# A change to a kernel

A Trainium2 kernel in raw Bass. Each change is traced through the code before it is run; then its result is given, and at the end why.

## The inputs

From the reference program:

~~~python
D_MODEL = 1024
BATCH = 1
SEQ = 256
DEPTH = 1
CHUNK = 64
EPS = 1e-6
ROPE_THETA = 10000.0
A_HEADS = 8
A_DK = 64
A_DV = 64
CONV_K = 4
B_HEADS = 8
B_KV_HEADS = 2
B_HD = 64
IDX_HEADS = 8
IDX_HD = 64
TOPK_MAX = 256
N_GROUPS = 4
EXPERTS_PER_GROUP = 4
N_EXPERTS = N_GROUPS * EXPERTS_PER_GROUP
TOPK_IN_GROUP = 2
D_EXPERT = 256
A_QK_W = A_HEADS * A_DK
A_V_W = A_HEADS * A_DV
B_Q_W = B_HEADS * B_HD
B_KV_W = B_KV_HEADS * B_HD
CONV_W = 2 * A_QK_W + A_V_W
IN_SPLITS = (
    ("a_q", A_QK_W), ("a_k", A_QK_W), ("a_v", A_V_W), ("a_z", A_V_W),
    ("a_beta", A_HEADS), ("a_alpha", A_HEADS),
    ("b_q", B_Q_W), ("b_k", B_KV_W), ("b_v", B_KV_W),
    ("i_q", IDX_HEADS * IDX_HD), ("i_k", IDX_HD), ("i_w", IDX_HEADS),
    ("gate_a", D_MODEL), ("gate_b", D_MODEL),
)
D_IN = sum(n for _, n in IN_SPLITS)
PLE_DIM = 256
HG_HEADS = 4
HG_DK = 128
HG_DV = 128
HG_KW = HG_HEADS * HG_DK
HG_VW = HG_HEADS * HG_DV
HG_CHUNK = 64
FOX_HEADS = 8
FOX_DH = 64
FOX_BLOCK = 128
def setup_inputs(seed=0):
    out = dict(first_inputs(seed))
    for name, value in second_inputs(seed + 1).items():
        if name != "x":
            out[name + "_2"] = value
    return out
def setup_inputs(seed=0):
    import zlib
    import numpy as np
    out = dict(_drawn_inputs(seed))
    spreads = {}
    factors = {'b_gate': 7.952,
     'a_norm_g': 3.815,
     'norm2_g': 2.89,
     'b_router_expert': 4.98,
     'norm_mix_g_2': 5.257,
     'hg_lb_logits_2': 8.0,
     'hg_onorm_g_2': 8.0,
     'fox_q_norm_g_2': 8.0,
     'fox_k_norm_g_2': 8.0,
     'norm_ffn_g_2': 15.409,
     'norm_ple_g_2': 200.0,
     'w_ple_gate_2': 23.808,
     'p_2': 8.0,
     'w_ple_proj_2': 8.0}
    for name, (base, spread) in spreads.items():
        noise = np.random.default_rng([zlib.crc32(name.encode()), seed]).standard_normal(out[name].shape)
        drawn = base * np.exp(spread * noise) if base else spread * noise
        out[name] = jnp.asarray(drawn.astype(out[name].dtype))
    for name, factor in factors.items():
        out[name] = (out[name] * factor).astype(out[name].dtype)
    return out
~~~

## The kernel

This version passes the check below. Parts that the changes do not touch are left out, as marked.

~~~python
from contextlib import ExitStack
import concourse.bass as bass
from concourse import mybir
F32 = mybir.dt.float32
F32R = mybir.dt.float32r
BF16 = mybir.dt.bfloat16
I32 = mybir.dt.int32
ALU = mybir.AluOpType
ACT = mybir.ActivationFunctionType
X = mybir.AxisListType.X
P = 128
S = 256
NT = S // P
DM = 1024
KD = DM // P
EPS = 1e-6
BIG = 1e30
# ... lines 18 to 23 stand in the diff
TOK_BLK = 470
N_TOK_BLK = TOK_W // TOK_BLK
HEADS, HD = 8, 64
KV_HEADS = 2
TOPK = 64
# ... lines 29 to 40 left out
CH = 2048
RAW = 4
SPL = 3
# ... lines 44 to 46 left out
R_N1, R_N2, R_NMIX, R_NFFN, R_NPLE, R_BG, R_CONV, R_LB, R_FIN, R_ALL = 0, 8, 16, 24, 32, 40, 56, 104, 112, 120
C_FIN, C_ALOG, C_DT, C_ANORM, C_RB, C_ONORM, C_FB, C_QN, C_KN, C_ALL = (
    0, 1024, 1032, 1040, 1104, 1124, 1252, 1260, 1324, 1388)
def two_block_program(nc, x, positions, norm1_g, w_in, b_gate, conv_w, a_log, dt_bias, a_norm_g,
# ... lines 51 to 57 left out
    with ctx:
# ... lines 59 to 63 left out
        def rows_by(w, cols):
            return w[:, cols].rearrange("(k p) n -> p k n", p=P)
        def half_rows(w, half, cols):
            return w[half * 512:(half + 1) * 512, cols].rearrange("(k p) n -> p k n", p=P)
        def add(src, shape=None):
# ... lines 69 to 75 stand in the diff
        PROJ = [[add(rows_by(w[0], slice(512 * c, 512 * c + 512))) for c in range(2)]
                for w in (w_proj_a, w_proj_b)]
        def by_half(w):
            by_k = [[add(half_rows(w, k, slice(512 * c, 512 * c + 512))) for c in range(2)] for k in range(2)]
            return [[by_k[k][c] for k in range(2)] for c in range(2)]
# ... lines 81 to 84 left out
        EXP = [[None] * 3 for _ in range(N_EXP)]
# ... lines 86 to 88 left out
        def down_chunk(s):
            EXP[s][2] = add(expert(w_exp_down, s, "(k p) n -> p k n"), (D_EXP // P, DM))
        EXP[0][0] = add(first_rows(0, 0), (KD // 2, D_EXP))
        FIRST = EXP[0][0]
        add(first_rows(0, 1), (KD // 2, D_EXP))
        EXP[0][1] = add(expert(w_exp_up, 0, "(p k) n -> p k n"), (KD, D_EXP))
        for s in range(1, N_EXP):
            EXP[s][0] = add(expert(w_exp_gate, s, "(p k) n -> p k n"), (KD, D_EXP))
            EXP[s][1] = add(expert(w_exp_up, s, "(p k) n -> p k n"), (KD, D_EXP))
            down_chunk(s - 1)
        down_chunk(N_EXP - 1)
        HGQF = [add(rows_by(wi2, slice(256 * c, 256 * c + 256))) for c in range(4)]
        TOK2 = [[add(half_rows(wi2, k, slice(TOK0_2 + 512 * b, TOK0_2 + 512 * (b + 1))))
                 for k in range(2)] for b in range(5)]
        GATE2 = [add(rows_by(wi2, slice(GATE0_2 + 256 * c, GATE0_2 + 256 * c + 256)))
                 for c in range(8)]
        PROJ2 = [[None, None] for _ in range(2)]
        for c in range(2):
            for j, w in enumerate((w_branch_a_2, w_branch_b_2)):
                PROJ2[j][c] = add(rows_by(w[0], slice(512 * c, 512 * c + 512)))
        OUT2 = by_half(w_out_2[0])
        FFN = [[None] * 3 for _ in range(FF_PAIRS)]
        for e in range(FF_PAIRS + 1):
            if e < FF_PAIRS:
                FFN[e][0] = add(rows_by(w_ffn_gate_2[0], slice(256 * e, 256 * e + 256)))
                FFN[e][1] = add(rows_by(w_ffn_up_2[0], slice(256 * e, 256 * e + 256)))
            if e >= 1:
                FFN[e - 1][2] = add(w_ffn_down_2[0, 256 * (e - 1):256 * e, :]
                                    .rearrange("(k p) n -> p k n", p=P))
        PLEP = add(rows_by(w_ple_proj_2[0], slice(0, DM)))
        PLEG = [[add(half_rows(w_ple_gate_2[0], k, slice(512 * c, 512 * c + 512)))
# ... lines 120 to 123 left out
        w_hi = sb("w_hi", [P, SPL, CH], F32R)
        w_lo = sb("w_lo", [P, SPL, CH], F32R)
        x_tok = sb("x_tok", [P, NT, DM])
        h_hi = sb("h_hi", [P, KD, S], F32R)
        h_lo = sb("h_lo", [P, KD, S], F32R)
        o_hi = sb("o_hi", [P, 8, S], F32R)
        o_lo = sb("o_lo", [P, 8, S], F32R)
        rt_hi = sb("rt_hi", [P, KD, 28], F32R)
        rt_lo = sb("rt_lo", [P, KD, 28], F32R)
        rt_raw = sb("rt_raw", [P, KD, 28])
        ident = sb("ident", [P, P])
        upto = sb("upto", [P, P])
        after = sb("after", [P, P])
# ... lines 137 to 141 left out
        chan = sb("chan", [P, R_ALL])
# ... lines 143 to 152 left out
        ps = ctx.enter_context(nc.psum_tensor("ps", [P, 8 * 512], F32))
        def bank(b, n=1):
            return ps[:, 512 * b:512 * (b + n)]
# ... lines 156 to 169 left out
        def mid(ap, n):
            return ap.unsqueeze(1).broadcast_to([ap.shape[0], n, ap.shape[1]])
        def last(ap, n):
            return ap.unsqueeze(len(ap.shape)).broadcast_to(list(ap.shape) + [n])
        def split3(ap, a):
            return ap.rearrange("p (a b) -> p a b", a=a)
        def split4(ap, a, b):
            return ap.rearrange("p (a b c) -> p a b c", a=a, b=b)
        xn = view(0, NT, DM)
# ... lines 179 to 181 left out
        z_t = view(3760, 12, S + 3)
# ... lines 183 to 217 left out
        root_rep, root_diag = view(20700, S), view(20956, NT, P)
        z2 = view(0, NT, TOK_W2)
        hq, hk, hb, hd, he = (view(5136 + 1024 * n, 8, P) for n in range(5))
# ... lines 221 to 237 left out
        ssq, rms, rstd = small[:, 0:2], small[:, 2:4], small[:, 4:6]
# ... lines 239 to 268 left out
        w_high, w_ready, w_used = sem("w_high"), sem("w_ready"), sem("w_used")
        s_x1 = sem("x_second_tile_loaded")
# ... lines 271 to 277 left out
        s_sq, s_ms, s_rt_n, s_xn, s_xt, s_hhi, s_h = (sem(n) for n in (
# ... lines 279 to 305 left out
        s_scaled, s_gate_sc, s_ple_half = (sem(n) for n in (
# ... lines 307 to 336 left out
        def at_chunk(c):
            return c // 2, slice(CHUNK * (c % 2), CHUNK * (c % 2) + CHUNK)
        def by_keys(j):
            if j < 2:
                return 0, slice(j, 8, 2)
            h0 = (j - 2) % 2 + 4 * ((j - 2) // 2)
            return 1, slice(h0, h0 + 3, 2)
        def heads_of(j):
            return list(range(8))[by_keys(j)[1]]
        PROJ_BANK = (((6, 2), (4, 0)), ((0, 2), (4, 6)))
        def key_bank(t, h):
            return (h % 2, h // 2) if t == 0 else (2 + h % 2 + 2 * (h // 4), (h % 4) // 2)
        block = ctx.enter_context(nc.Block())
        @block.sync
# ... lines 351 to 357 stand in the diff
                             (R_NFFN, norm_ffn_g_2), (R_NPLE, norm_ple_g_2), (R_BG, b_gate)):
                    n = v.shape[1] // P
                    sp.dma_start(rows[r:r + n, :], v[0].rearrange("(r p) -> r p", p=P)).then_inc(s_rows, 16)
                sp.dma_start(rows[R_CONV:R_CONV + 48, :],
                             conv_w[0].rearrange("k (c p) -> (k c) p", p=P)).then_inc(s_rows, 16)
                sp.dma_start(rows[R_LB:R_LB + 8, :],
                             hg_lb_logits_2.rearrange("k (c p) -> (k c) p", p=P)).then_inc(s_rows, 16)
                sp.dma_start(rows[R_FIN:R_FIN + 8, :],
                             final_norm_g.rearrange("(r p) -> r p", p=P)).then_inc(s_rows, 16)
            def repeated_rows():
                for c, v in ((C_FIN, final_norm_g.unsqueeze(0)), (C_ALOG, a_log), (C_DT, dt_bias),
                             (C_ANORM, a_norm_g), (C_RB, b_router_group), (C_RB + 4, b_router_expert),
                             (C_ONORM, hg_onorm_g_2), (C_FB, fox_f_bias_2), (C_QN, fox_q_norm_g_2),
                             (C_KN, fox_k_norm_g_2)):
                    n = v.shape[1]
                    sp.dma_start(rep[:, c:c + n], v.broadcast_to([P, n])).then_inc(s_rep, 16)
# ... lines 374 to 380 stand in the diff
                    sp.dma_start(rt_raw[:, :, 0:4], w_router_group[0].rearrange("(k p) n -> p k n", p=P)).then_inc(s_rt, 16)
                    sp.dma_start(rt_raw[:, :, 4:20], w_router_expert[0].rearrange("(k p) n -> p k n", p=P)).then_inc(s_rt, 16)
                    sp.dma_start(rt_raw[:, :, 20:28],
                                  wi2[:, TOK0_2 + Z2_F:GATE0_2].rearrange("(k p) n -> p k n", p=P)).then_inc(s_rt, 16)
                    sp.dma_start(gain_p[:, :], norm2_g[0].rearrange("(p k) -> p k", p=P)).then_inc(s_rt, 16)
                if i == FIRST:
                    sp.wait_ge(s_order, 1)
                for pos in range(N_GROUPS):
                    if i == EXP[PER_GROUP * pos][0]:
                        group[pos] = sp.value_load(order_i[0:1, pos:pos + 1], min_val=0, max_val=N_EXP - PER_GROUP)
                if FIRST <= i <= EXP[N_EXP - 1][2]:
                    src = src(group)
                if i >= RAW:
                    sp.wait_ge(w_ready, i - RAW + 1)
                dst = raw[:, slot, 0:kt * n].rearrange("p (k n) -> p k n", k=kt)
                sp.dma_start(dst, src).then_inc(w_in_sem[slot], 16)
            for c in range(2):
                for t in range(NT):
                    cols = slice(512 * c, 512 * c + 512)
                    sp.wait_ge(s_result, 2 * c + t + 1)
                    sp.dma_start(out[0][P * t:P * t + P, cols], res[:, t, cols]).then_inc(s_out, 16)
            sp.wait_ge(s_out, 64)
        @block.gpsimd
        def _(pool):
            n_pool = [0]
            def step(ins):
                n_pool[0] += 1
                ins.then_inc(s_pool, 1)
                pool.wait_ge(s_pool, n_pool[0])
            step(pool.memset(ident[:, :], 0.0))
            pool.affine_select(out=ident[:, :], in_=ident[:, :], compare_op=ALU.not_equal,
# ... lines 412 to 414 left out
            pool.tensor_copy(ident_bf[:, :], ident[:, :]).then_inc(s_const, 1)
# ... lines 416 to 423 left out
            for n, s in enumerate(LEVELS):
# ... lines 425 to 435 left out
            for c in range(2):
# ... lines 437 to 439 left out
                pool.tensor_copy(ident_c[rows_c], ident[rows_c, rows_c]).then_inc(s_const, 1)
# ... lines 441 to 443 left out
            for n in range(1, len(C_LEVELS)):
                for t in range(NT):
                    if n >= 3:
                        pool.wait_ge(s_prod_ps, 2 * (n - 3) + t + 1)
                    pool.tensor_tensor(lev[n % 2][:, t], a_t[:, t], mid(lvl_c[:, n, :], HEADS),
                                       ALU.mult).then_inc(s_lev, 1)
            pool.wait_ge(s_rrep, 1)
            for c in range(8):
                pool.wait_ge(s_gate_ev2, c + 1)
                g = gate2[:, 2 * c:2 * c + 2, :]
                pool.tensor_tensor(g, g, mid(root_rep, 2), ALU.mult).then_inc(s_gate_sc, 1)
        @block.scalar
        def _(act):
            n_act, split_at = [0], [0]
            def step(ins):
                n_act[0] += 1
                ins.then_inc(s_act, 1)
                act.wait_ge(s_act, n_act[0])
            def ahead(i, end=N_CH):
                while split_at[0] < min(i + SPL, end):
                    j = split_at[0]
                    _, kt, n = chunks[j]
                    act.wait_ge(w_in_sem[j % RAW], 16 * (j // RAW + 1))
                    if j >= SPL:
                        act.wait_ge(w_used, j - SPL + 1)
                    act.activation(w_hi[:, j % SPL, 0:kt * n], raw[:, j % RAW, 0:kt * n],
                                   ACT.Copy).then_inc(w_high, 1)
                    split_at[0] += 1
            def high(turn, gains, bs=range(4)):
                for b in bs:
                    act.wait_ge(s_xt, 4 * turn + b + 1)
                    for k in (2 * b, 2 * b + 1):
                        src = bank(TURN_BANK[turn][b] if turn else b)
                        act.activation(h_hi[:, k, :], split3(src, 2)[:, k % 2, :], ACT.Copy,
                                       scale=gains[:, k:k + 1]).then_inc(s_hhi, 1)
            def first_norm():
                act.wait_ge(s_const, 2)
                act.activation(primed, ones[:, 0:1], ACT.Sqrt)
                for t in range(NT):
# ... lines 483 to 493 stand in the diff
                for t in range(NT):
                    act.activation(junk[:, t, cols], x_tok[:, t, cols], ACT.Square,
                                   accum_out=ssq4[:, c, t:t + 1]).then_inc(s_sq, 1)
            def norm(n, turn, row, between=lambda: None):
                act.activation(primed, ones[:, 0:1], ACT.Sqrt)
                gains = chan[:, row:row + 8]
                high(turn, gains, (0, 1))
                squares(turn, 0)
# ... lines 502 to 508 stand in the diff
                squares(2, 0)
                act.activation(primed, ones[:, 0:1], ACT.Sqrt)
                squares(2, 1)
                high(2, gain_mix, (2, 3))
                ahead(HGQF[0])
                for c in range(2):
                    cols = slice(512 * c, 512 * c + 512)
                    act.wait_ge(s_xg, c + 1)
# ... lines 517 to 524 stand in the diff
            ahead(0)
            def conv_silu(c):
                act.wait_ge(s_conv, c + 1)
                act.activation(y_t[:, 2 * c:2 * c + 2, :], y_t[:, 2 * c:2 * c + 2, :],
                               ACT.Silu).then_inc(s_silu_y, 1)
            for c in range(6):
                ahead(CONV[c])
                act.wait_ge(w_used, CONV[c] + 1)
                act.activation(z_t[:, 2 * c:2 * c + 2, 3:S + 3], split3(bank(c % 4), 2),
                               ACT.Copy).then_inc(s_conv_ev, 1)
                if c:
                    conv_silu(c - 1)
            conv_silu(5)
            act.wait_ge(s_rt, 64)
            act.activation(rt_hi[:, :, :], rt_raw[:, :, :], ACT.Copy).then_inc(s_rt_hi, 1)
            def tok_in(b):
                act.wait_ge(w_used, TOK[b][1] + 1)
# ... lines 542 to 549 left out
            def gate_out(G, c, dst, ev):
                act.wait_ge(w_used, G[c] + 1)
                act.activation(dst[:, 2 * c:2 * c + 2, :], split3(bank(6 + c % 2), 2),
# ... lines 553 to 555 left out
            def gate_bias(tile):
                return chan[:, R_BG + tile:R_BG + tile + 1]
            def gate_sigmoid(c):
                act.wait_ge(w_used, GATE[c] + 1)
# ... lines 560 to 575 left out
            act.activation(nrm, nrm, ACT.Sqrt).then_inc(s_l2r, 1)
# ... lines 577 to 590 left out
            for n, b in enumerate((3, 2)):
# ... lines 592 to 597 left out
            def turned(dst, n, first_bank, sig, done):
                for j in range(n):
                    act.wait_ge(sig, j + 1)
                    act.activation(dst(j), bank(first_bank(j)), ACT.Copy).then_inc(done, 1)
# ... lines 602 to 652 left out
            act.activation(nrm[:, :, 0:8], nrm[:, :, 0:8], ACT.Sqrt).then_inc(s_orr, 1)
# ... lines 654 to 689 left out
            def merge_high(PR, first):
                for c in range(2):
                    ahead(PR[1][c])
                    act.wait_ge(s_merge, first + c + 1)
                    act.activation(h_hi[:, 4 * c:4 * c + 4, :], ga[c], ACT.Copy).then_inc(s_merge_hi, 1)
# ... lines 695 to 698 left out
            def ffn(F, first):
                for e in range(len(F)):
                    ahead(F[e][0])
                    act.wait_ge(s_scaled, 4 + e + 1)
# ... lines 703 to 708 left out
            def gathered_high(k):
                act.wait_ge(s_sp_ps, PS_GATHER + k)
                act.activation(xs_hi[:, k, :], bank((4 + k) % 8)[:, 0:S], ACT.Copy,
                               scale=gain_p[:, k:k + 1]).then_inc(s_sp_act, 1)
            def routing():
# ... lines 714 to 719 left out
                ahead(FIRST + 1 - SPL)
                for k in range(4, 6):
                    gathered_high(k)
                ahead(FIRST + 2 - SPL)
                for k in range(6, 8):
                    gathered_high(k)
                ahead(FIRST + 4 - SPL)
# ... lines 727 to 733 left out
            def sparse_experts():
                for s in range(N_EXP):
                    if s:
                        ahead(EXP[s][0])
                    act.wait_ge(w_used, EXP[s][1])
# ... lines 739 to 742 left out
                    for n, w in enumerate(WINDOWS[s // PER_GROUP]):
# ... lines 744 to 751 left out
                    if s == 2 * PER_GROUP + 1:
                        act.wait_ge(w_used, EXP[2 * PER_GROUP - 1][2] + 1)
# ... lines 754 to 758 left out
                act.wait_ge(w_used, EXP[N_EXP - 1][2] + 1)
                slots_out_high(1, 1)
                ahead(EXP[N_EXP - 1][2])
            merge_high(PROJ, 0)
            keep(OUT, FIRST)
# ... lines 764 to 770 stand in the diff
                act.activation(cols_t[0:n, :], bank(b)[0:n, 256:512], ACT.Copy).then_inc(s_cols, 1)
# ... lines 772 to 779 stand in the diff
            cols_to_sbuf(6, 8, 1)
            ahead(TOK2[0][0])
            act.wait_ge(s_fg, 1)
            act.activation(hd, hk, ACT.Ln).then_inc(s_logf, 1)
            def tok_out(b):
                act.wait_ge(w_used, TOK2[b][1] + 1)
# ... lines 786 to 811 left out
            act.activation(nrm2, nrm2, ACT.Sqrt).then_inc(s_l2r, 1)
# ... lines 813 to 819 left out
            act.activation(nrm[:, :, 0:4], nrm[:, :, 0:4], ACT.Sqrt).then_inc(s_orr, 1)
# ... lines 821 to 852 left out
            for c in range(2):
                ahead(PLEG[c][0])
                ahead(PLEG[c][1])
                for t in range(NT):
                    if t == 0:
                        act.wait_ge(s_ple_half, c + 2)
                    else:
                        act.wait_ge(w_used, PLEG[c][1] + 1)
# ... lines 861 to 863 left out
        def _(pe):
            def chunk(i):
                pe.wait_ge(w_ready, i + 1)
                _, kt, n = chunks[i]
                return [w[:, i % SPL, 0:kt * n].rearrange("p (k n) -> p k n", k=kt) for w in (w_hi, w_lo)]
            def weights_still(i, outs, a_hi, a_lo, turn=None, ks=None, first=0, last=True):
                hi, lo = chunk(i)
                kt = chunks[i][1]
                whole = ks is None
                ks = range(kt) if whole else ks
                for c, o in enumerate(outs):
                    cols = slice(P * (first + c), P * (first + c) + P)
                    for k in ks:
                        if turn is not None and c == 0:
                            wait_h(turn, k)
                        pe.matmul(o, hi[:, k, cols], a_hi[:, k, :],
                                  start=(k == 0 and (whole or c == 0)), stop=False)
                        pe.matmul(o, hi[:, k, cols], a_lo[:, k, :], start=False, stop=False)
                        last_mm = pe.matmul(o, lo[:, k, cols], a_hi[:, k, :], start=False,
# ... lines 883 to 888 stand in the diff
                for (t, c), o in outs.items():
                    tok = slice(P * t, P * t + P)
                    cols = slice(512 * c, min(n, 512 * c + 512))
                    for k in range(kt):
                        if turn is not None and t == 0:
                            wait_h(turn, k0 + k)
                        pe.matmul(o, a_hi[:, k, tok], hi[:, k, cols], start=(first and k == 0), stop=False)
                        pe.matmul(o, a_hi[:, k, tok], lo[:, k, cols], start=False, stop=False)
                        last_mm = pe.matmul(o, a_lo[:, k, tok], hi[:, k, cols], start=False,
                                            stop=(end and k == kt - 1))
                return last_mm if sig is False else last_mm.then_inc(w_used if sig is None else sig, 1)
            def turn_x(turn, meanwhile=lambda: None):
                for t in range(NT):
                    pe.wait_ge(s_xn, 2 * turn + t + 1)
                    for b in range(4):
                        for k in (2 * b, 2 * b + 1):
                            m = pe.transpose(split3(bank(b), 2)[:, k % 2, P * t:P * t + P],
                                             xn[:, t, P * k:P * k + P], ident[:, :])
# ... lines 907 to 909 left out
            def turn_half(turn, c):
                pe.wait_ge(s_x_half, 2 * (turn - 1) + c + 1)
                for b in (2 * c, 2 * c + 1):
                    for k in (2 * b, 2 * b + 1):
                        for t in range(NT):
                            m = pe.transpose(split3(bank(TURN_BANK[turn][b]), 2)[:, k % 2, P * t:P * t + P],
                                             x_tok[:, t, P * k:P * k + P], ident[:, :])
                    m.then_inc(s_xt, 1)
            def root_rows(b, count):
                pe.wait_ge(s_diag, count)
                for t in range(NT):
                    m = pe.matmul(bank(b)[:, P * t:P * t + P], ones[:, :], root_diag[:, t, :], start=True, stop=True)
                m.then_inc(s_rrep_ps, 1)
# ... lines 923 to 928 stand in the diff
            for c in range(6):
# ... lines 930 to 936 stand in the diff
                    pe.transpose(bank(7)[:, 0:R_ALL], rows[:, :], ident[0:R_ALL, 0:R_ALL]).then_inc(s_chan_ps, 1)
            def tok_block(T, b, width, base, between=lambda: None):
                if base + b >= 2:
                    pe.wait_ge(s_tok_ev, base + b - 1)
                outs = {(t, 0): bank(4 + 2 * (b % 2) + t)[:, 0:width] for t in range(NT)}
                weights_move(T[b][0], outs, h_hi, h_lo, True, False)
                between()
                weights_move(T[b][1], outs, h_hi[:, 4:8], h_lo[:, 4:8], False, True)
            def project(PR, n, c, j, qs=range(4)):
                outs = [split3(bank(PROJ_BANK[n][c][j] + q // 2), 2)[:, q % 2, :] for q in qs]
                weights_still(PR[j][c], outs, o_hi[:, 4 * j:4 * j + 4], o_lo[:, 4 * j:4 * j + 4], first=qs[0],
                              last=qs[-1] == 3)
            def mix(PR, OU, n):
# ... lines 950 to 955 left out
                for k in range(2):
                    if k == 1:
                        pe.wait_ge(s_merged, 2 * n + 2)
                    a = h_hi[:, 4 * k:4 * k + 4], h_lo[:, 4 * k:4 * k + 4]
                    for c in range(2):
                        outs = {(t, 0): bank(PROJ_BANK[n][0][c] + t) for t in range(NT)}
                        if c == 1 and k == 1:
                            weights_move(OU[c][k], {(0, 0): outs[0, 0]}, *a, False, True, sig=False)
                            turn_half(2 * n + 1, 0)
                            weights_move(OU[c][k], {(1, 0): outs[1, 0]}, *a, False, True)
                        else:
                            weights_move(OU[c][k], outs, *a, k == 0, k == 1)
            def gate_chunk(G, c, ev, ks=None):
# ... lines 969 to 971 left out
                weights_still(G[c], [b[:, 0, :], b[:, 1, :]], h_hi, h_lo, None, ks)
            def turn_y(js):
                for j in js:
# ... lines 975 to 977 left out
                    for c in range(4):
                        m = pe.transpose(bank(j % 4)[:, P * c:P * c + P],
                                         y_t[:, 4 * g + c, P * t:P * t + P], ident[:, :])
# ... lines 981 to 985 left out
            outs = {(t, 0): bank(6 + t)[:, 0:TOK_BLK] for t in range(NT)}
            weights_move(TOK[1][0], outs, h_hi, h_lo, True, False)
            turn_y(range(4, 6))
            weights_move(TOK[1][1], outs, h_hi[:, 4:8], h_lo[:, 4:8], False, True)
# ... lines 990 to 1243 left out
            def tokens_still(i, outs, ks=range(KD), ready=lambda k: None):
                hi, lo = chunk(i)
# ... lines 1246 to 1253 left out
                last_mm.then_inc(w_used, 1)
# ... lines 1255 to 1297 left out
            def down(s, cs, sig):
# ... lines 1299 to 1301 left out
                hi, lo = chunk(EXP[s][2])
# ... lines 1303 to 1345 left out
            def ffn(F, first, begun, before_last):
                for e in range(len(F) + 1):
# ... lines 1348 to 1359 left out
                    if e >= 1:
                        pe.wait_ge(s_a, first + e)
                        b = 2 * ((e - 1) % 2)
                        if e < len(F):
                            outs = {(t, c): bank(2 * c + t) for t in range(NT) for c in range(2)}
# ... lines 1365 to 1389 left out
            for n in range(len(LEVELS) + 1):
# ... lines 1391 to 1404 left out
                outs = {(t, 0): bank(4 + 2 * (b % 2) + t) for t in range(NT)}
# ... lines 1406 to 1467 left out
            weights_still(FFN[0][0], first_gate, h_hi, h_lo, 3, range(4, 8))
            root_rows(6, 2)
            weights_still(FFN[0][1], first_up, h_hi, h_lo, None, range(4, 8))
            def turn_p():
                pe.wait_ge(s_p, 16)
                for k in range(2):
                    for t in range(NT):
                        m = pe.transpose(split3(bank(6), 2)[:, k, P * t:P * t + P],
                                         p_tok[:, t, P * k:P * k + P], ident[:, :])
# ... lines 1477 to 1484 left out
            for c in range(2):
                outs = {(t, 0): bank(2 * c + t) for t in range(NT)}
                turn = 4 if c == 0 else None
                weights_move(PLEG[c][0], outs, h_hi, h_lo, True, False, turn)
                weights_move(PLEG[c][1], {(0, 0): bank(2 * c)}, h_hi[:, 4:8], h_lo[:, 4:8], False, True, turn, 4,
                             sig=s_ple_half)
                weights_move(PLEG[c][1], {(1, 0): bank(2 * c + 1)}, h_hi[:, 4:8], h_lo[:, 4:8], False, True)
        @block.vector
        def _(dve):
            n_dve, split_at = [0], [0]
            mult, add_, sub = ALU.mult, ALU.add, ALU.subtract
            def step(ins):
                n_dve[0] += 1
                ins.then_inc(s_dve, 1)
                dve.wait_ge(s_dve, n_dve[0])
# ... lines 1500 to 1503 left out
            def ahead(i, end=N_CH):
                while split_at[0] < min(i + SPL, end):
                    j = split_at[0]
                    _, kt, n = chunks[j]
                    dve.wait_ge(w_high, j + 1)
                    dve.tensor_tensor(w_lo[:, j % SPL, 0:kt * n], raw[:, j % RAW, 0:kt * n],
                                      w_hi[:, j % SPL, 0:kt * n].bitcast(F32), sub).then_inc(w_ready, 1)
                    split_at[0] += 1
            def low(turn, gains, bs=range(4)):
                for b in bs:
                    dve.wait_ge(s_hhi, 8 * (turn - (turn > 1)) + 2 * b + 2)
                    for k in (2 * b, 2 * b + 1):
                        src = bank(TURN_BANK[turn][b] if turn else b)
                        dve.scalar_tensor_tensor(h_lo[:, k, :], split3(src, 2)[:, k % 2, :],
                                                 gains[:, k:k + 1],
                                                 h_hi[:, k, :].bitcast(F32), mult, sub).then_inc(s_h, 1)
            def turned_columns(bs):
                for b in bs:
                    dve.wait_ge(s_xt, 4 + b + 1)
# ... lines 1523 to 1544 stand in the diff
                    m = dve.tensor_scalar(root_diag[:, t, :], ident[:, :], root[:, t:t + 1], None, mult)
                m.then_inc(s_diag, 1)
            def root_rows(b, count):
                dve.wait_ge(s_rrep_ps, count)
                dve.tensor_copy(root_rep, bank(b)[:, 0:S]).then_inc(s_rrep, 1)
                dve.wait_ge(s_rrep, count)
            def final_and_mix():
                def times_gain(c):
                    cols = slice(512 * c, 512 * c + 512)
                    dve.tensor_tensor(xg[:, :, cols], x_tok[:, :, cols],
                                      mid(rep[:, C_FIN + 512 * c:C_FIN + 512 * c + 512], NT), mult).then_inc(s_xg, 1)
                dve.wait_ge(s_x_half, 4)
                low(2, gain_mix, (0, 1))
# ... lines 1558 to 1560 left out
                low(2, gain_mix, (2, 3))
                ahead(HGQF[0])
                dve.wait_ge(s_sq, sum(SQUARES[0:4]))
                step(dve.tensor_tensor(ssq, ssq4[:, 0], ssq4[:, 1], add_))
                step(dve.tensor_scalar(rms4[:, 0:2], ssq, 1.0 / DM, EPS, mult, add_))
# ... lines 1566 to 1572 stand in the diff
                for t in range(NT):
                    m = mark(dve.tensor_scalar(x_tok[:, t], xg[:, t], rstd4[:, t:t + 1], None, mult))
                dve.wait_ge(s_dve, m)
            first_norm()
            ahead(0)
            dve.wait_ge(s_chan_ps, 2)
            dve.tensor_copy(chan[:, 8:R_ALL], bank(7)[:, 8:R_ALL]).then_inc(s_chan, 1)
            dve.wait_ge(s_chan, 2)
            dve.tensor_tensor(gain_mix, chan[:, R_FIN:R_FIN + 8], chan[:, R_NMIX:R_NMIX + 8], mult)
            l0, l1 = chan[:, R_LB:R_LB + 4], chan[:, R_LB + 4:R_LB + 8]
# ... lines 1583 to 1585 left out
            step(dve.memset(z_t[:, :, 0:3], 0.0))
            for c in range(6):
                ahead(CONV[c])
                dve.wait_ge(s_conv_ev, c + 1)
                for k in range(4):
                    for ct in (2 * c, 2 * c + 1):
                        w = chan[:, R_CONV + 12 * k + ct:R_CONV + 12 * k + ct + 1]
                        taps = z_t[:, ct, k:k + S]
# ... lines 1594 to 1605 left out
            step(dve.tensor_tensor(cs[:, 1], last(pos_f[:, :], 32), mid(over[:, 0, :], 2), mult))
# ... lines 1607 to 1622 left out
            dve.tensor_tensor(rt_raw[:, :, 0:20], rt_raw[:, :, 0:20], last(chan[:, R_N2:R_N2 + 8], 20),
# ... lines 1624 to 1636 left out
            dve.tensor_scalar(nrm_all, nrm_all, EPS, None, add_).then_inc(s_l2s, 1)
# ... lines 1638 to 1650 left out
            dve.scalar_tensor_tensor(glog, sp1, -1.0, mid(alog, 2), mult, mult).then_inc(s_glog, 1)
# ... lines 1652 to 1697 left out
            for t in range(NT):
                step(dve.tensor_tensor(prod[:, t], a_t[:, t], mid(lvl_c[:, 0, :], HEADS), mult))
                dve.tensor_tensor(inv_t[:, t], mid(ident_c, HEADS), prod[:, t], sub).then_inc(s_inv0, 1)
# ... lines 1701 to 1740 left out
            def o_norm(o, o_sq, n, heads, dim, gain, z, middle):
# ... lines 1742 to 1746 left out
                dve.tensor_scalar(nr, nr, 1.0 / dim, EPS, mult, add_).then_inc(s_ors, 1)
# ... lines 1748 to 1804 left out
            def masked(t):
                for j in (range(2), range(2, 6))[t]:
# ... lines 1807 to 1809 left out
                    dve.tensor_tensor(prob[:, t, hs, 0:k], split3(bank(j), n),
                                      mid(work[:, t, 0:k], n), add_).then_inc(s_msk, 1)
# ... lines 1812 to 1835 left out
            def gate_first(PR, n, halves):
# ... lines 1837 to 1839 left out
                for c in halves:
                    dve.wait_ge(w_used, PR[0][c] + 1)
# ... lines 1842 to 1854 left out
            def mix(PR, OU, n, row, end=N_CH):
                for c in range(2):
# ... lines 1857 to 1860 left out
                    dve.wait_ge(w_used, PR[1][c] + 1)
# ... lines 1862 to 1870 left out
                for c in range(2):
                    dve.wait_ge(w_used, OU[c][1] + 1)
# ... lines 1873 to 1886 left out
            def ffn(F, first, before_sum):
                for e in range(len(F)):
                    ahead(F[e][0])
                    dve.wait_ge(w_used, F[e][0] + 1)
                    if e >= 2:
                        dve.wait_ge(s_a, first + e - 1)
                    dve.tensor_tensor(act_s[:, e % 2], split3(bank(4 + 2 * (e % 2)), 2), mid(root_rep, 2),
                                      mult).then_inc(s_scaled, 1)
                    ahead(F[e][1])
                    dve.wait_ge(w_used, F[e][1] + 1)
# ... lines 1897 to 1907 left out
                for c in range(2):
# ... lines 1909 to 1911 left out
                    else:
                        dve.wait_ge(w_used, F[-1][2] + 1)
                    dve.scalar_tensor_tensor(x_tok[:, 0, cols], down[:, 0, c], r_ffn[:, 0:1],
                                             x_tok[:, 0, cols], mult, add_)
                    dve.scalar_tensor_tensor(x_tok[:, 1, cols], down[:, 1, c], r_ffn[:, 1:2],
                                             x_tok[:, 1, cols], mult, add_).then_inc(s_x_half, 1)
# ... lines 1918 to 1931 left out
            def sparse_experts():
                for s in range(N_EXP):
# ... lines 1934 to 1939 left out
                    dve.wait_ge(w_used, EXP[s][1] + 1)
# ... lines 1941 to 1994 left out
            step(dve.tensor_tensor(cmp16, mid(key4, 4), last(key4, 4), ALU.is_gt))
            step(dve.tensor_reduce(ord4, cmp16, X, add_))
            step(dve.tensor_tensor(sel16, last(seq, 4), mid(ord4, 4), ALU.is_equal))
            step(dve.tensor_tensor(cmp16, sel16, mid(group4, 4), mult))
# ... lines 1999 to 2001 left out
            step(dve.tensor_tensor(cmp16, mid(ord4, 4), last(ord4, 4), ALU.is_lt))
            step(dve.tensor_tensor(cmp16, cmp16, mid(counts, 4), mult))
            step(dve.tensor_reduce(start4, cmp16, X, add_))
            step(dve.tensor_tensor(in_group, split3(bank(2)[:, 0:8], 2), mid(start4, 2), add_))
# ... lines 2006 to 2012 left out
            step(dve.reciprocal(gs3, gs3))
# ... lines 2014 to 2022 left out
            ahead(FIRST + 1 - SPL)
            step(dve.tensor_reduce(gs1, e1h, X, add_))
            step(dve.reciprocal(gs1, gs1))
# ... lines 2026 to 2028 left out
            ahead(FIRST + 2 - SPL)
# ... lines 2030 to 2037 left out
                              e1h.unsqueeze(2).broadcast_to([P, NT, 4, 4]), mult)
            dve.tensor_copy(scal[:, :, 16], r_moe).then_inc(s_comb, 1)
            ahead(FIRST + 3 - SPL)
            dve.wait_ge(s_sp_ps, PS_SCAL)
            dve.tensor_copy(slot_scal, split3(bank(0)[:, 0:34], 2)).then_inc(s_sl, 1)
# ... lines 2043 to 2061 stand in the diff
                m = dve.tensor_scalar(two, two, lbc[:, h:h + 1], lb[:, h:h + 1], mult, add_)
            m.then_inc(s_fg, 1)
            ahead(TOK2[0][0])
            dve.wait_ge(s_logf, 1)
            step(dve.tensor_scalar(hk, hk, -1.0, 1.0, mult, add_))
# ... lines 2067 to 2070 left out
            flat_b, flat_d, flat_e, flat_k, flat_q = (v.rearrange("p a b -> p (a b)") for v in (hb, hd, he, hk, hq))
            for n in range(len(LEVELS) + 1):
# ... lines 2073 to 2081 left out
                mask = ident[:, :] if n == 0 else lvl[:, n - 1, :]
                dve.copy_predicated(hsc, mid(mask, 8).bitcast(I32), split3(bank(2 * (n % 2), 2), 8)).then_inc(s_hsc, 1)
# ... lines 2084 to 2094 left out
            by_tile = [v.rearrange("p (h t) i -> p h t i", t=2) for v in (hb, he, hk, hq)]
# ... lines 2096 to 2102 left out
            step(dve.tensor_tensor(sp1, z2[:, :, Z2_F:Z2_F + 8], mid(rep[:, C_FB:C_FB + 8], 2), add_))
# ... lines 2104 to 2112 left out
            dve.tensor_scalar(nrm2, nrm2, 1.0 / HD, EPS, mult, add_).then_inc(s_l2s, 1)
            ahead(GATE2[0])
            dve.wait_ge(s_l2r, 2)
            step(dve.reciprocal(nrm2, nrm2))
# ... lines 2117 to 2159 left out
            for c in range(2):
                for t in range(NT):
# ... lines 2162 to 2164 left out
                    dve.tensor_tensor(res[:, t, cols], res[:, t, cols], x_tok[:, t, cols], add_).then_inc(s_result, 1)
# ... lines 2166 to 2192 left out
~~~

## The check

Each version is built for the chip and then run in the instruction-level simulator with its race detector on. The run must end, and the outputs must be finite and agree with the reference within bounds. A version can fail by a data race, a semaphore race, a deadlock, NaN or inf, wrong values, a read of memory that it has not written, or a refusal by the build. The simulator fills memory that was never written with NaN and refuses most reads of bytes that still belong to an earlier tile. The race detector takes semaphore waits and drains, with what follows from them, as order. Queue order serves between TensorE's matmuls and transposes, except in the row-tile case below; on another engine it does not order a compute instruction's write after an earlier compute instruction's read, whatever the distance. It also counts as data races, when nothing orders them, two engines on one PSUM bank and 32-partition quadrant, reads included; two matmuls from different row tiles of one tiling mode into one bank and quadrant; and two Pool instructions in which different Q7 cores both read or both write the same 16 partitions, the cores being counted from each operand's start partition. A wait on an engine's compute instruction covers its earlier compute instructions. Most reads of SBUF or PSUM bytes last written under another tensor's name are refused, padding included.

## Change 1, to the kernel above

~~~diff
--- before.py
+++ after.py
@@ -18,6 +18,7 @@
 TAKEN = -3e38
 A_W = 512
 CONV_W = 3 * A_W
+D_CONV = 256
 TOK0 = CONV_W
 Z_Z, Z_BETA, Z_ALPHA, Z_BQ, Z_BV, Z_IQ, Z_IW, TOK_W = 0, 512, 520, 528, 1168, 1296, 1872, 1880
 GATE0 = TOK0 + TOK_W
@@ -69,7 +70,8 @@
             chunks.append((src,) + tuple(shape or src.shape[1:]))
             return len(chunks) - 1
         wi, wi2 = w_in[0], w_in_2[0]
-        CONV = [add(rows_by(wi, slice(256 * c, 256 * c + 256))) for c in range(6)]
+        CONV_PART = [add(half_rows(wi, k, slice(0, 256))) for k in range(2)]
+        CONV = [CONV_PART[1]] + [add(rows_by(wi, slice(256 * c, 256 * c + 256))) for c in range(1, 6)]
         TOK = [[add(half_rows(wi, k, slice(TOK0 + TOK_BLK * b, TOK0 + TOK_BLK * (b + 1))))
                 for k in range(2)] for b in range(N_TOK_BLK)]
         GATE = [add(rows_by(wi, slice(GATE0 + 256 * c, GATE0 + 256 * c + 256))) for c in range(8)]
@@ -351,7 +353,6 @@
         def _(sp):
             group = {}
             sp.dma_start(x_tok[:, 0], x[0, 0:P]).then_inc(s_x, 16)
-            sp.dma_start(x_tok[:, 1], x[0, P:2 * P]).then_inc(s_x1, 16)
             sp.dma_start(rows[R_N1:R_N1 + 8, :], norm1_g[0].rearrange("(r p) -> r p", p=P)).then_inc(s_first_row, 16)
             def setup_rows():
                 for r, v in ((R_N2, norm2_g), (R_NMIX, norm_mix_g_2),
@@ -374,7 +375,7 @@
                 sp.dma_start(over[:, 0, :], rope_freq.broadcast_to([P, 32])).then_inc(s_rep, 16)
             for i, (src, kt, n) in enumerate(chunks):
                 slot = i % RAW
-                if i == 1:
+                if i == CONV[0] + 1:
                     setup_rows()
                 if i == RAW:
                     repeated_rows()
@@ -483,11 +484,13 @@
                     act.wait_ge((s_x, s_x1)[t], 16)
                     act.activation(junk[:, t], x_tok[:, t], ACT.Square,
                                    accum_out=ssq[:, t:t + 1]).then_inc(s_sq, 1)
-                act.wait_ge(s_ms, 1)
-                act.activation(rms, rms, ACT.Sqrt).then_inc(s_rt_n, 1)
-                ahead(-2)
+                    act.wait_ge(s_ms, t + 1)
+                    act.activation(rms[:, t:t + 1], rms[:, t:t + 1], ACT.Sqrt).then_inc(s_rt_n, 1)
+                ahead(CONV_PART[0] + 1 - SPL)
                 act.wait_ge(s_chan, 1)
-                high(0, chan[:, R_N1:R_N1 + 8])
+                high(0, chan[:, R_N1:R_N1 + 8], (0, 1))
+                ahead(CONV_PART[1] + 1 - SPL)
+                high(0, chan[:, R_N1:R_N1 + 8], (2, 3))
             def squares(turn, c):
                 cols = slice(512 * c, 512 * c + 512)
                 act.wait_ge(s_x_half, 2 * (turn - 1) + c + 1)
@@ -502,7 +505,7 @@
                 high(turn, gains, (2, 3))
                 between()
                 squares(turn, 1)
-                act.wait_ge(s_ms, n + 1)
+                act.wait_ge(s_ms, n + 2)
                 act.activation(rms, rms, ACT.Sqrt).then_inc(s_rt_n, 1)
             def final_and_mix():
                 high(2, gain_mix, (0, 1))
@@ -517,8 +520,9 @@
                     for t in range(NT):
                         act.activation(junk2[:, t, cols], xg[:, t, cols], ACT.Square,
                                        accum_out=ssg4[:, c, t:t + 1]).then_inc(s_sq, 1)
-                act.wait_ge(s_ms, 4)
+                act.wait_ge(s_ms, 5)
                 act.activation(rms4, rms4, ACT.Sqrt).then_inc(s_rt_n, 2)
+            act.dma_start(x_tok[:, 1], x[0, P:2 * P]).then_inc(s_x1, 16)
             with nc.allow_non_contiguous_dma("256 positions, one word each"):
                 act.dma_start(pos_i[:, :], positions[0].rearrange("(t p) -> p t", p=P)).then_inc(s_pos, 16)
             first_norm()
@@ -764,7 +768,7 @@
             act.activation(primed, ones[:, 0:1], ACT.Sqrt)
             for c in range(2):
                 squares(1, c)
-            act.wait_ge(s_ms, 2)
+            act.wait_ge(s_ms, 3)
             act.activation(rms, rms, ACT.Sqrt).then_inc(s_rt_n, 1)
             def cols_to_sbuf(b, n, count):
                 act.wait_ge(s_cols_ps, count)
@@ -772,8 +776,10 @@
             routing()
             sparse_experts()
             final_and_mix()
+            ahead(HGQF[2])
             for c in range(4):
-                ahead(HGQF[min(c + 1, 3)])
+                if c == 2:
+                    ahead(HGQF[3])
                 act.wait_ge(s_scaled, c + 1)
                 dst = (hq if c < 2 else hk).rearrange("p a b -> p (a b)")[:, 512 * (c % 2):512 * (c % 2) + 512]
                 act.activation(dst, dst, ACT.Silu if c < 2 else ACT.Sigmoid).then_inc(s_hev, 1)
@@ -883,6 +889,39 @@
                                             stop=(k == kt - 1 and (whole or c == len(outs) - 1)))
                 if last and ks[-1] == kt - 1:
                     last_mm.then_inc(w_used, 1)
+            def first_chunk(i, outs):
+                k0 = 4 * (i - CONV_PART[0])
+                hi, lo = (w[:, i % SPL, 0:4 * D_CONV].rearrange("p (k n) -> p k n", k=4) for w in (w_hi, w_lo))
+                pe.wait_ge(w_high, i + 1)
+                for k in range(4):
+                    pe.wait_ge(s_hhi, k0 + k + 1)
+                    for c, o in enumerate(outs):
+                        pe.matmul(o, hi[:, k, P * c:P * c + P], h_hi[:, k0 + k, :],
+                                  start=(k0 + k == 0 and c == 0), stop=False)
+                    if k == 0:
+                        pe.wait_ge(w_ready, i + 1)
+                    for c, o in enumerate(outs):
+                        pe.matmul(o, lo[:, k, P * c:P * c + P], h_hi[:, k0 + k, :], start=False, stop=False)
+                for k in range(4):
+                    wait_h(0, k0 + k)
+                    for c, o in enumerate(outs):
+                        m = pe.matmul(o, hi[:, k, P * c:P * c + P], h_lo[:, k0 + k, :], start=False,
+                                      stop=(k0 + k == KD - 1 and c == 1))
+                m.then_inc(w_used, 1)
+            def low_weights_last(i, outs):
+                hi, lo = (w[:, i % SPL, 0:KD * D_CONV].rearrange("p (k n) -> p k n", k=KD) for w in (w_hi, w_lo))
+                pe.wait_ge(w_high, i + 1)
+                for c, o in enumerate(outs):
+                    for k in range(KD):
+                        for h in (h_hi, h_lo):
+                            pe.matmul(o, hi[:, k, P * c:P * c + P], h[:, k, :],
+                                      start=(k == 0 and c == 0 and h is h_hi), stop=False)
+                pe.wait_ge(w_ready, i + 1)
+                for c, o in enumerate(outs):
+                    for k in range(KD):
+                        m = pe.matmul(o, lo[:, k, P * c:P * c + P], h_hi[:, k, :], start=False,
+                                      stop=(k == KD - 1 and c == 1))
+                m.then_inc(w_used, 1)
             def weights_move(i, outs, a_hi, a_lo, first, end, turn=None, k0=0, sig=None):
                 hi, lo = chunk(i)
                 kt, n = chunks[i][1:]
@@ -923,6 +962,8 @@
             def wait_h(turn, k):
                 pe.wait_ge(s_h, 8 * turn + max(k + 1, 2 - (turn == 2)))
             pe.wait_ge(s_const, 1)
+            for _ in range(32):
+                pe.transpose(bank(6)[:, 0:P], ident[:, :], ident[:, :])
             pe.wait_ge(s_first_row, 16)
             pe.transpose(bank(7)[:, 0:8], rows[R_N1:R_N1 + 8, :], ident[0:8, 0:8]).then_inc(s_chan_ps, 1)
             turn_x(0)
@@ -930,7 +971,14 @@
                 if c >= 4:
                     pe.wait_ge(s_conv_ev, c - 3)
                 b = split3(bank(c % 4), 2)
-                weights_still(CONV[c], [b[:, 0, :], b[:, 1, :]], h_hi, h_lo, 0 if c == 0 else None)
+                outs = [b[:, 0, :], b[:, 1, :]]
+                if c == 0:
+                    for i in CONV_PART:
+                        first_chunk(i, outs)
+                elif c == 1:
+                    low_weights_last(CONV[c], outs)
+                else:
+                    weights_still(CONV[c], outs, h_hi, h_lo)
                 if c == 0:
                     pe.wait_ge(s_rows, 128)
                     pe.wait_ge(s_chan, 1)
@@ -1523,22 +1571,25 @@
                     dve.tensor_copy(x_cols[:, 2 * b:2 * b + 2, :],
                                     split3(bank(TURN_BANK[1][b]), 2)).then_inc(s_h, 2)
             def first_norm():
-                dve.wait_ge(s_sq, 2)
-                dve.tensor_scalar(rms, ssq, 1.0 / DM, EPS, mult, add_).then_inc(s_ms, 1)
-                dve.wait_ge(s_rt_n, 1)
-                step(dve.reciprocal(rstd, rms))
-                for t in range(NT):
-                    dve.tensor_scalar(xn[:, t], x_tok[:, t], rstd[:, t:t + 1], None, mult).then_inc(s_xn, 1)
+                for t in range(NT):
+                    of_t = slice(t, t + 1)
+                    dve.wait_ge(s_sq, t + 1)
+                    dve.tensor_scalar(rms[:, of_t], ssq[:, of_t], 1.0 / DM, EPS, mult, add_).then_inc(s_ms, 1)
+                    dve.wait_ge(s_rt_n, t + 1)
+                    step(dve.reciprocal(rstd[:, of_t], rms[:, of_t]))
+                    dve.tensor_scalar(xn[:, t], x_tok[:, t], rstd[:, of_t], None, mult).then_inc(s_xn, 1)
                 dve.wait_ge(s_chan_ps, 1)
                 dve.tensor_copy(chan[:, R_N1:R_N1 + 8], bank(7)[:, 0:8]).then_inc(s_chan, 1)
-                ahead(-2)
+                ahead(CONV_PART[0] + 1 - SPL)
                 dve.wait_ge(s_chan, 1)
-                low(0, chan[:, R_N1:R_N1 + 8])
+                low(0, chan[:, R_N1:R_N1 + 8], (0, 1))
+                ahead(CONV_PART[1] + 1 - SPL)
+                low(0, chan[:, R_N1:R_N1 + 8], (2, 3))
             def root_of(n, dst):
                 dve.wait_ge(s_sq, sum(SQUARES[0:n + 1]))
                 step(dve.tensor_tensor(ssq, ssq4[:, 0], ssq4[:, 1], add_))
                 dve.tensor_scalar(rms, ssq, 1.0 / DM, EPS, mult, add_).then_inc(s_ms, 1)
-                dve.wait_ge(s_rt_n, n + 1)
+                dve.wait_ge(s_rt_n, n + 2)
                 step(dve.reciprocal(dst, rms))
             def diagonal(root):
                 for t in range(NT):
@@ -1566,7 +1617,7 @@
                 dve.tensor_tensor(ssg, ssg4[:, 0], ssg4[:, 1], add_)
                 step(dve.tensor_scalar(rms4[:, 2:4], rms4[:, 0:2], EPS, None, mult))
                 dve.scalar_tensor_tensor(rms4[:, 2:4], ssg, 1.0 / DM, rms4[:, 2:4], mult, add_).then_inc(s_ms, 2)
-                dve.wait_ge(s_rt_n, 4)
+                dve.wait_ge(s_rt_n, 5)
                 step(dve.reciprocal(rstd4, rms4))
                 diagonal(rstd4[:, 2:4])
                 dve.wait_ge(s_xt, 12)
@@ -2043,19 +2094,20 @@
             dve.wait_ge(s_sl, 1)
             sparse_experts()
             final_and_mix()
-            ahead(HGQF[1])
+            ahead(HGQF[2])
             root_rows(7, 1)
+            for c in range(4):
+                if c == 3:
+                    ahead(HGQF[3])
+                dst = (hq if c < 2 else hk).rearrange("p a b -> p (a b)")[:, 512 * (c % 2):512 * (c % 2) + 512]
+                dve.wait_ge(w_used, HGQF[c] + 1)
+                dve.tensor_tensor(split3(dst, 2), split3(bank(c), 2), mid(root_rep, 2), mult).then_inc(s_scaled, 1)
             dve.wait_ge(s_lbe, 1)
             step(dve.tensor_tensor(lbt, lb, lbc, add_))
             step(dve.reciprocal(lbt, lbt))
             step(dve.tensor_tensor(lb, lb, lbt, mult))
             step(dve.tensor_tensor(lbc, lbc, lbt, mult))
             step(dve.memset(hsc, 0.0))
-            for c in range(4):
-                ahead(HGQF[min(c + 1, 3)])
-                dst = (hq if c < 2 else hk).rearrange("p a b -> p (a b)")[:, 512 * (c % 2):512 * (c % 2) + 512]
-                dve.wait_ge(w_used, HGQF[c] + 1)
-                dve.tensor_tensor(split3(dst, 2), split3(bank(c), 2), mid(root_rep, 2), mult).then_inc(s_scaled, 1)
             dve.wait_ge(s_hev, 4)
             for h in range(HG_HEADS):
                 two = hk[:, 2 * h:2 * h + 2, :]
~~~

### Trace

**Step 1. The diff in order.**
- Constants: `D_CONV = 256` is new.
- Chunk list: `CONV_PART` holds two half-row chunks (kt 4, n 256) at indices 0 and 1. `CONV[0]` is index 1, `CONV[1]` is 2, and every later chunk moves up by one.
- SP: the load of `x_tok[:, 1]` leaves this queue. `setup_rows()` runs at i = 2.
- ACT `first_norm`: square, `s_ms` wait and square root go per tile. `high` is split into (0, 1) and (2, 3), with `ahead` between them.
- ACT waits on `s_ms`: `n + 2`, 5 and 3. The `x_tok[:, 1]` load is now on the ACT queue.
- ACT after `final_and_mix`: `ahead(HGQF[2])`, then `ahead(HGQF[3])` at c = 2.
- PE: new `first_chunk` and `low_weights_last`. There are 32 warm-up transposes into bank 6, and CONV 0 and 1 use the new functions.
- DVE: per-tile `first_norm`, split `low`, `s_rt_n` waits `n + 2` and 5. The HGQF scaling loop moves ahead of the `lb` work.

**Step 2. Chunk arithmetic.** `ahead(CONV_PART[0] + 1 - SPL)` has the bound 0 + 1 - 3 + 3 = 1, so it splits chunk 0 alone. The second call has bound 2 and splits chunk 1. `ahead(0)` has bound 3 and splits chunk 2. Both ACT and DVE make the same calls, so `w_high` and `w_ready` each go 1, 2, 3. A half chunk has 4 × 256 = 1024 columns out of 2048, and `first_chunk` views `0:4 * D_CONV`, exactly what was written. `low_weights_last` views 8 × 256 = 2048 columns of slot 2. The sizes agree.

**Step 3. Is a norm counter off by one?** `first_norm` now gives `s_ms` two increments rather than one. The second norm brings it to 3, where ACT waits for 3. The final pair adds 2 for 5, where ACT waits for 5. A later norm with n = 4 brings it to 6 = n + 2. `s_rt_n` goes 2, 3, 5, 6 and the DVE waits are `n + 2` and 5. The counts are consistent.

**Step 4. Can the per-tile norm deadlock or race?** ACT squares tile 0 (`s_sq` 1) and waits for `s_ms` 1. DVE waits for `s_sq` 1, writes `rms[:, 0:1]`, and waits for `s_rt_n` 1. ACT then takes the root in place and goes on to tile 1. While ACT handles column 1, DVE writes `rstd` column 0 and `xn[:, 0]`, which are other bytes. `step` covers the reciprocal before `rstd` is used as a scalar. DVE reads `x_tok[:, 1]` only after `s_sq` 2, which follows ACT's wait on `s_x1`. The moved load is thus ordered for this reader.

**Step 5. Warm-up transposes.** They write `bank(6)[:, 0:P]` from `ident` after `s_const` 1. The first such increment comes after the `affine_select` in Pool's order, though lines 412 to 414 are left out. No other engine is shown reading bank 6 this early, and the next printed user is TensorE itself. TensorE's PSUM writes land in issue order, as the Trainium skill's PSUM page states. Nothing to follow here.

**Step 6. Who holds bank 0 when the first convolution chunk starts?** `turn_x(0)` writes `split3(bank(b), 2)[:, k % 2, ...]` for b = 0..3, so bank 0 holds the transposed tiles k = 0 (columns 0 to 255) and k = 1 (columns 256 to 511). ACT's `high` has `src = bank(TURN_BANK[turn][b] if turn else b)`, so with turn 0 it reads bank 0 for b = 0, twice, incrementing `s_hhi` to 1 and then 2. DVE's `low` waits for `s_hhi` 2 and reads the same bank 0 for k = 0 and k = 1, incrementing `s_h` to 1 and 2. Bank 0 is free only at `s_h` 2.

The output for c = 0 is `b = split3(bank(c % 4), 2)`, that is bank 0 again: `outs[0]` covers columns 0 to 255 and `outs[1]` covers 256 to 511.

**Step 7. Does a wait still guard that reuse?** The removed call went through `wait_h(turn, k)`, `s_h >= 8 * turn + max(k + 1, 2 - (turn == 2))`. For turn 0 and k = 0 that is `s_h` 2, which kept the first matmul behind both reads of bank 0 by DVE and, through `s_hhi`, both by ACT.

`first_chunk(0, outs)` at k = 0 runs:
- `pe.wait_ge(w_high, 1)`, met when ACT has split chunk 0, before `high` even starts;
- `pe.wait_ge(s_hhi, 1)`, met after ACT's first read of bank 0;
- `pe.matmul(o, hi[...], h_hi[:, 0, :], start=True ...)` into bank 0, columns 0 to 255, then the c = 1 matmul into columns 256 to 511.

At `s_hhi` 1, ACT's activation for k = 1 has not been waited for; it reads bank 0, columns 256 to 511. DVE's two `scalar_tensor_tensor` reads need `s_hhi` 2, so they cannot have been covered by `s_hhi` 1.

**Step 8. Could some other wait order them?** `pe.wait_ge(w_ready, 1)` stands after the first two matmuls, and `w_ready` 1 is incremented before `low` starts, so it covers no bank 0 read. `wait_h(0, k0 + k)` comes only in the second loop, after sixteen matmuls into bank 0. `s_xt`, which `high` waits on, orders the transposes before the reads, the other direction. `low` waits for `s_hhi` and never for anything that these matmuls signal. The reads and the writes are unordered on every schedule, across the same partitions and the same bank.

The PSUM page says that a TensorE write beside a ScalarE or VectorE read on one bank and quadrant collides, whatever the columns. Here even the bytes are the same: DVE's `low` for k = 0 may read partial convolution sums in place of the transposed x, spoiling `h_lo`.

**Step 9. The second half.** `first_chunk(1, ...)` also writes only bank 0, after the first call's `wait_h` up to k = 3, so its writes are behind the b = 0 reads. `low_weights_last` writes bank 1 after `s_h` 8. Neither repeats the fault.

**Step 10. HGQF reorder.** ACT's `ahead(HGQF[2])` splits up to index HGQF[2] + 2, needing `w_used` HGQF[2], so HGQF[0] and HGQF[1] must be consumed. `final_and_mix` has already made those ready. At c = 2, `ahead(HGQF[3])` needs HGQF[2] consumed, whose low half is ready, and DVE's first three scalings ask nothing of ACT's third step. No cycle appears in the printed lines; PE's part there is left out.

**Step 11. Weighing.** The counters, sizes and the moved load hold. The one fault is the write of bank 0 after `s_hhi` 1, while ACT's k = 1 read and both DVE reads of the bank are still to come. It is unordered on every schedule and is met in the first convolution chunk. Wrong values could follow from the same overlap, but the unordered PSUM access should be reported first. The forecast is a data race.

Verdict before the run: it fails with a data race (chance of passing: 4 in 100).

### Result

The version failed with a data race.

~~~text
PsumBankConflict: PSUM bank conflict (core 0): PE WRITE(ps) and the earlier Activation READ(ps) both use PSUM bank 0, partitions 0-31, and nothing orders them: the earlier instruction is Activation instruction #10 and engine PE is only synchronized with Activation instructions through #9.
Prior Instruction I-629 : ACT Activation out=[dt.float32r@h_hi_set+256:[[2048, 128], [1, 256]]] in=[dt.float32@ps_set+256:[[4096, 128], [1, 256]], 0, dt.float32@chan_set+1:[[120, 128], [1, 1]], 0] func=ActivationFunctionType.Copy  update:S[h_high]++1
Current Instruction I-1734 :  PE Matmult wait:S[h_high]>=1 out=[dt.float32@ps_set:[[4096, 128], [1, 256]]] in=[dt.float32r@h_hi_set:[[2048, 128], [1, 256]], dt.float32r@w_hi_set:[[6144, 128], [1, 128]]] start_tensor_calc=True stop_tensor_calc=False tile_size=(128, 128) tile_position=(0, 0) 
~~~

## Trying a fix

Steps 6 to 8 found this. ACT #10, I-629, is `high`'s k = 1 read at `ps_set+256`, beside PE's I-1734 writing `ps_set` after `h_high` 1, which covers ACT only through #9. The first output needs a bank that no pending `high` or `low` reads.

~~~diff
--- before.py
+++ after.py
@@ -535,5 +535,5 @@
                 ahead(CONV[c])
                 act.wait_ge(w_used, CONV[c] + 1)
-                act.activation(z_t[:, 2 * c:2 * c + 2, 3:S + 3], split3(bank(c % 4), 2),
+                act.activation(z_t[:, 2 * c:2 * c + 2, 3:S + 3], split3(bank(c % 4 if c else 4), 2),
                                ACT.Copy).then_inc(s_conv_ev, 1)
                 if c:
@@ -971,5 +971,5 @@
                 if c >= 4:
                     pe.wait_ge(s_conv_ev, c - 3)
-                b = split3(bank(c % 4), 2)
+                b = split3(bank(c % 4 if c else 4), 2)
                 outs = [b[:, 0, :], b[:, 1, :]]
                 if c == 0:
~~~

Bank 4 holds none of the turned tiles, so the early matmuls meet no read. ACT evacuates the same bank, and PE waits for `s_conv_ev` 1 at c = 4, before the token blocks reuse bank 4. Bank 0 is next written behind `s_h` 8. The remaining risk lies in left-out users of bank 4, the aliasing of `junk` with `xn`, and the PE side of the HGQF reorder. Chance of passing: 85 in 100.

The patched version passed the check.

The run confirms the patch, which was not run on a chip: moving the output to bank 4 cures the conflict and adds no wait, so the early start on `s_hhi` stays. It also settles, for the check only, the forecast's doubts about left-out lines, the other users of bank 4 among them. "The first output needs a bank" is too strong: a `wait_h(0, k0)` before the first matmul of `first_chunk` would order it too, giving up that early start.

## Why change 1 failed

The rule comes from the PSUM page of the Trainium skill: two engines may not meet on one bank and quadrant, even at different columns. Before the change, `weights_still` called `wait_h(turn, k)`, which for k = 0 covered both engines' reads of bank 0. By that page an overlap on a chip raises an error and spoils reads, and DVE could also read overwritten bytes (not run).

The trace in hindsight. The forecast of a data race was right, and steps 6 to 8 decided it. Step 3's later norm with n = 4, step 4's "other bytes" (the view of `junk` is not printed), step 5's view of earlier use of bank 6, and step 10's PE side rest on left-out lines. The patched version keeps the norm counters, the per-tile norm, the moved load, the warm-up transposes and the HGQF order unchanged, so the simulator's pass settles those doubts for the check, not for the chip.

To carry over. When matmuls are let start on an earlier, finer semaphore count, check what the old wait also guarded: here it released the output's PSUM bank, which still held transposed input for both ACT and DVE.
